# A change to a kernel

A Trainium2 kernel in Tile for eight cores. Each change is traced through the code before it is run; then its result is given, and at the end why.

## The inputs

From the reference program:

~~~python
D_MODEL = 1024
BATCH = 1
SEQ = 256
DEPTH = 2
HEAD_DIM = 64
N_HEADS = D_MODEL // HEAD_DIM
H_DSA = N_HEADS // 2
H_FOX = N_HEADS - H_DSA
D_LATENT = D_MODEL // 8
H_IDX = 8
D_IDX = 64
TOPK_MAX = 256
Q_BLOCK = 128
D_FF = ((8 * D_MODEL // 3 + 127) // 128) * 128
N_BUCKETS = 32
MAX_DISTANCE = 128
EPS = 1e-6
NEG = -1e30
kernel_name = 'hybrid_dsa_fox_macaron'
_drawn_inputs = setup_float32
def setup_float32(seed: int = 0) -> dict:
    key = jax.random.key(0)
    ks = jax.random.split(key, 20)
    in_width = H_DSA * HEAD_DIM + D_LATENT + H_IDX * D_IDX + D_IDX + H_IDX + 3 * H_FOX * HEAD_DIM + H_FOX
    f32 = jnp.float32
    def nrm(k, shape, fan_in):
        return jax.random.normal(k, shape, f32) * (fan_in ** -0.5)
    def gain(k, shape):
        return 1.0 + 0.05 * jax.random.normal(k, shape, f32)
    return {
        'x': jax.random.normal(ks[0], (BATCH, SEQ, D_MODEL), f32),
        'ffn1_norm': gain(ks[1], (DEPTH, D_MODEL)),
        'ffn1_gate': nrm(ks[2], (DEPTH, D_MODEL, D_FF), D_MODEL),
        'ffn1_up': nrm(ks[3], (DEPTH, D_MODEL, D_FF), D_MODEL),
        'ffn1_down': nrm(ks[4], (DEPTH, D_FF, D_MODEL), D_FF),
        'mix_norm': gain(ks[5], (DEPTH, D_MODEL)),
        'w_in': nrm(ks[6], (DEPTH, D_MODEL, in_width), D_MODEL),
        'b_forget': 2.0 + 3.0 * jax.random.uniform(ks[7], (DEPTH, H_FOX), f32),
        'ckv_norm': gain(ks[8], (DEPTH, D_LATENT)),
        'w_uk': nrm(ks[9], (DEPTH, D_LATENT, H_DSA, HEAD_DIM), D_LATENT),
        'w_uv': nrm(ks[10], (DEPTH, D_LATENT, H_DSA, HEAD_DIM), D_LATENT),
        'w_out': nrm(ks[11], (DEPTH, D_MODEL, D_MODEL), D_MODEL),
        'ffn2_norm': gain(ks[12], (DEPTH, D_MODEL)),
        'ffn2_gate': nrm(ks[13], (DEPTH, D_MODEL, D_FF), D_MODEL),
        'ffn2_up': nrm(ks[14], (DEPTH, D_MODEL, D_FF), D_MODEL),
        'ffn2_down': nrm(ks[15], (DEPTH, D_FF, D_MODEL), D_FF),
        'rel_bias': 0.5 * jax.random.normal(ks[16], (N_BUCKETS, H_DSA), f32),
        'final_norm': gain(ks[17], (D_MODEL,)),
    }
def setup_float32(seed=0):
    import zlib
    import numpy as np
    out = dict(_drawn_inputs(seed))
    spreads = {}
    factors = {}
    for name, (base, spread) in spreads.items():
        noise = np.random.default_rng([zlib.crc32(name.encode()), seed]).standard_normal(out[name].shape)
        drawn = base * np.exp(spread * noise) if base else spread * noise
        out[name] = __import__('jax').numpy.asarray(drawn.astype(out[name].dtype))
    for name, factor in factors.items():
        out[name] = (out[name] * factor).astype(out[name].dtype)
    return out
def setup_inputs():
    return {k: jnp.asarray(v).astype(jnp.bfloat16) for k, v in setup_float32(0).items()}
~~~

## The kernel

This version passes the check below. Lines that stand in the diff are not repeated here, as marked.

~~~python
import math
import ml_dtypes
import numpy as np
import concourse.bass as bass
from concourse import mybir
dt = mybir.dt
ALU = mybir.AluOpType
ACT = mybir.ActivationFunctionType
AX = mybir.AxisListType
BF, F32 = dt.bfloat16, dt.float32
NCORE = 8
D = 1024
S = 256
L = 2
FF = 2816
FC = FF // NCORE
KC = D // 128
EPS = 1e-6
NEG = -1e30
TAKEN = -3e38
TOPK = 64
GROUPS = [list(range(NCORE))]
def input_shard_spec():
    ax = ("core_a", "core_b", "hbm")
    return {
        "ffn1_gate": (None, None, ax),
        "ffn1_up": (None, None, ax),
        "ffn1_down": (None, ax, None),
        "ffn2_gate": (None, None, ax),
        "ffn2_up": (None, None, ax),
        "ffn2_down": (None, ax, None),
    }
def _bucket(dist):
    n = np.maximum(dist, 0)
    nf = np.maximum(n, 1).astype(np.float32)
    large = 16 + (np.log(nf / np.float32(16)) / np.float32(math.log(128 / 16)) * np.float32(16)).astype(np.int32)
# ... lines 37 to 49 stand in the diff
    onehot[_bucket(255 - j)[past], j[past]] = 1.0
# ... lines 51 to 64 stand in the diff
    with (
        tc.sbuf_pool(name="const", bufs=1) as cp,
        tc.sbuf_pool(name="weights", bufs=1) as wp,
        tc.sbuf_pool(name="recv", bufs=1) as rp,
        tc.sbuf_pool(name="work", bufs=2) as kp,
        tc.psum_pool(name="psum", bufs=1) as pp,
    ):
        def ctile(shape, dtype, name, pool=cp):
# ... lines 73 to 200 stand in the diff
                inc = cc.remote_dma_broadcast_einops(dst, src, remote_sem=sem, repeat="R p f -> S p R f")
                cc.wait_inc(sem, inc, acquire=[dst])
            def scatter(dst, src):
# ... lines 204 to 249 stand in the diff
                        for k in ks:
                            n = 128 if k < 2 else 96
                            for i in range(4):
                                c = b * 4 + i
                                pe.matmul(
                                    pd[b][:, i, :], Dn[0:n, k, c * 128 : c * 128 + 128], act[0:n, k, :],
                                    start=(k == 0 and i == 0), stop=(k == 2), skip_group_check=True,
                                )
# ... lines 258 to 269 stand in the diff
                nm = wk([128, 1], F32, name + "nm")
                ve.tensor_reduce(nm[:], pl[:, 0:n], AX.X, ALU.max, negate=True)
                p = wk([128, 256], BF, name + "p")
                sm = wk([128, 1], F32, name + "sm")
                ac.activation(p[:, 0:n], pl[:, 0:n], ACT.Exp, bias=nm[:], accum_out=sm[:])
                rs = wk([128, 1], F32, name + "rs")
# ... lines 276 to 310 stand in the diff
                ac.activation(fa[:], pc[0:1, :], ACT.Abs, bias=W["bf"][:])
# ... lines 312 to 439 stand in the diff
~~~

## The check

Each version is built for the chip and then run in the instruction-level simulator with its race detector on. The run must end, and the outputs must be finite and agree with the reference within bounds. A version can fail by a data race, a semaphore race, a deadlock, NaN or inf, wrong values, a read of memory that it has not written, or a refusal by the build. The simulator fills memory that was never written with NaN and refuses most reads of bytes that still belong to an earlier tile. Tile gives a tile its slot at its first write; tiles of one tag take their slots in the order in which the code first writes them, while other ready work may be reordered; a deadlock over slots is found when the kernel is built.

## Change 1, to the kernel above

~~~diff
--- before.py
+++ after.py
@@ -37,13 +37,17 @@
     return np.where(n < 16, n, np.minimum(large, 31))
 def _tables():
     bf = ml_dtypes.bfloat16
-    c128 = np.zeros((128, 128 + 128 + 128 + 128), np.float32)
+    c128 = np.zeros((128, 512), np.float32)
     c128[:, 0:128] = np.eye(128)
     c128[:, 128:256] = 1.0
     q, s = np.arange(128)[:, None], np.arange(128)[None, :]
     c128[:, 256:384] = np.where(s <= q, 0.0, NEG)
     c128[0:16, 384:512] = np.repeat(np.eye(16), 8, axis=1)
-    sel = np.repeat(np.eye(16), 8, axis=0).astype(np.float32)
+    row = np.arange(128)
+    par, qr, pair = row // 64, row % 64 // 4, row % 4
+    f32 = np.zeros((128, 144), np.float32)
+    f32[row, qr] = 1.0
+    f32[2 * pair + par, 16 + row] = 1.0
     j = np.arange(384)
     onehot = np.zeros((33, 384), np.float32)
     past = j <= 255
@@ -51,14 +55,14 @@
     onehot[32, ~past] = NEG
     t = 128 + 16 * np.arange(8)[:, None, None] + np.arange(16)[None, :, None]
     masks = np.where(np.arange(256)[None, None, :] <= t, 0.0, NEG).astype(np.float32)
-    return c128.astype(bf), sel, onehot.astype(bf), masks
+    return c128.astype(bf), f32, onehot.astype(bf), masks
 def kernel(tc, ins, outs):
     nc = tc.nc
     x, out = ins["x"], outs[0]
     pe, ve, ac, po, sy = nc.tensor, nc.vector, nc.scalar, nc.gpsimd, nc.sync
-    t128, tsel, tone, tmask = _tables()
+    t128, tf32, tone, tmask = _tables()
     c128_d = nc.inline_tensor(t128, name="c128")
-    sel_d = nc.inline_tensor(tsel, name="csel")
+    f32_d = nc.inline_tensor(tf32, name="cf32")
     one_d = nc.inline_tensor(tone, name="conehot")
     mask_d = nc.inline_tensor(tmask, name="cmask")
     pid = sy.partition_id()
@@ -73,128 +77,129 @@
             return pool.tile(shape, dtype, name=name, tag=name)
         def wk(shape, dtype, name, bufs=2):
             return kp.tile(shape, dtype, name=name, tag=name, bufs=bufs)
-        def bank(shape, dtype=F32):
-            return pp.tile(shape, dtype, name="bank", tag="bank", bufs=6)
+        BUFS = {"gu": 3, "dn": 2, "m": 3}
+        def bank(tag, shape, dtype=F32):
+            return pp.tile(shape, dtype, name=tag, tag=tag, bufs=BUFS[tag])
         xo = ctile([16, 2, D], BF, "xo")
         sy.dma_start(out=xo[:], in_=x[0].rearrange("(two p) d -> p two d", two=2)[bass.ds(pid * 16, 16)])
         c128 = ctile([128, 512], BF, "c128")
         sy.dma_start(out=c128[:], in_=c128_d[:, :])
         ident, ones, maskf, selT = c128[:, 0:128], c128[:, 128:256], c128[:, 256:384], c128[0:16, 384:512]
-        names = ["ffn1_norm", "mix_norm", "ffn2_norm"]
-        gains = {}
-        for n in names:
-            g = ctile([128, L, KC], BF, "g_" + n)
-            with nc.allow_non_contiguous_dma(reason="small"):
-                ac.dma_start(out=g[:], in_=ins[n].rearrange("l (c p) -> p l c", p=128))
-            gf = ctile([128, L, KC], F32, "gf_" + n)
-            ve.tensor_scalar(gf[:], g[:], 32.0, None, ALU.mult)
-            gains[n] = gf
-        g = ctile([128, 1, KC], BF, "g_fin")
-        with nc.allow_non_contiguous_dma(reason="small"):
-            ac.dma_start(out=g[:, 0, :], in_=ins["final_norm"].rearrange("(c p) -> p c", p=128))
-        gf = ctile([128, 1, KC], F32, "gf_fin")
-        ve.tensor_scalar(gf[:], g[:], 32.0, None, ALU.mult)
-        gains["final"] = gf
-        sel = ctile([128, 16], F32, "sel")
-        ac.dma_start(out=sel[:], in_=sel_d[:, :])
-        win = ctile([33, 272], BF, "win")
-        sy.dma_start(out=win[:], in_=one_d[:, bass.ds(112 - pid * 16, 272)])
-        masks = ctile([16, 256], F32, "masks")
-        sy.dma_start(out=masks[:], in_=mask_d[bass.ds(pid, 1), :, :].squeeze(0))
+        graw = ctile([56, 128], BF, "graw")
+        for i, n in enumerate(("ffn1_norm", "mix_norm", "ffn2_norm")):
+            ac.dma_start(out=graw[i * 16 : i * 16 + 16, :], in_=ins[n].rearrange("l (c p) -> (l c) p", p=128))
+        ac.dma_start(out=graw[48:56, :], in_=ins["final_norm"].rearrange("(c p) -> c p", p=128))
+        gains = ctile([128, 7, KC], F32, "gains")
+        f32c = ctile([128, 144], F32, "f32c")
+        ac.dma_start(out=f32c[:], in_=f32_d[:, :])
+        sel, headsel = f32c[:, 0:16], f32c[0:8, 16:144]
         relw = ctile([33, 31 * 8], BF, "relw")
         po.memset(relw[:], 0.0)
         po.memset(relw[32:33, 120:128], 1.0)
         ac.dma_start(out=relw[0:32, 120:128], in_=ins["rel_bias"][:, :])
-        negone = ctile([1, 128], F32, "negone")
+        negone, posone = ctile([1, 128], F32, "negone"), ctile([1, 128], F32, "posone")
         po.memset(negone[:], -1.0)
-        epsd, epsc = ctile([128, 1], F32, "epsd"), ctile([128, 1], F32, "epsc")
-        po.memset(epsd[:], D * EPS)
-        po.memset(epsc[:], 128 * EPS)
-        posone = ctile([1, 128], F32, "posone")
         po.memset(posone[:], 1.0)
+        one8 = ctile([8, 1], F32, "one8")
+        po.memset(one8[:], 1.0)
+        chunks = []
+        def load(ns, out_, in_):
+            with nc.allow_non_contiguous_dma(reason="columns of a weight"):
+                chunks.append((ns, sy.dma_start(out=out_, in_=in_)))
         def load_ffn(l, which):
             G = ctile([128, KC * FC + 32], BF, f"G{l}{which}", wp)
             U = ctile([128, KC * FC + 32], BF, f"U{l}{which}", wp)
             Dn = ctile([128, 3, D], BF, f"D{l}{which}", wp)
             po.memset(G[:, KC * FC:], 0.0)
             po.memset(U[:, KC * FC:], 0.0)
-            for t, n in ((G, "gate"), (U, "up")):
-                sy.dma_start(
-                    out=t[:, 0 : KC * FC].rearrange("p (c f) -> p c f", c=KC),
-                    in_=ins[f"ffn{which}_{n}"][l].rearrange("(c p) f -> p c f", p=128),
-                )
+            for k in range(0, KC, 4):
+                for t, n in ((G, "gate"), (U, "up")):
+                    load(
+                        1077,
+                        t[:, k * FC : (k + 4) * FC].rearrange("p (c f) -> p c f", c=4),
+                        ins[f"ffn{which}_{n}"][l].rearrange("(c p) f -> p c f", p=128)[:, k : k + 4, :],
+                    )
             dsrc = ins[f"ffn{which}_down"][l]
-            sy.dma_start(out=Dn[:, 0:2, :], in_=dsrc[0:256].rearrange("(k p) f -> p k f", p=128))
-            sy.dma_start(out=Dn[0:96, 2, :], in_=dsrc[256:352])
+            load(795, Dn[:, 0, :], dsrc[0:128])
+            load(795, Dn[:, 1, :], dsrc[128:256])
+            load(596, Dn[0:96, 2, :], dsrc[256:352])
             return G, U, Dn
         def load_mix(l):
             W = {}
             w = ins["w_in"][l].rearrange("(c p) f -> p c f", p=128)
-            for n, width in (("a", 128), ("b", 128), ("c", 128), ("g", 192)):
+            for n, width in (("qi", 512), ("kw", 72), ("a", 128), ("c", 128), ("g", 192)):
                 W[n] = ctile([128, KC, width], BF, f"W{n}{l}", wp)
             po.memset(W["c"][:, :, 0:64], 0.0)
-            with nc.allow_non_contiguous_dma(reason="narrow columns"):
-                sy.dma_start(out=W["a"][:, :, 0:64], in_=w[:, :, bass.ds(640 + pid * 64, 64)])
-                sy.dma_start(out=W["a"][:, :, 64:128], in_=w[:, :, bass.ds(pid * 64, 64)])
-                sy.dma_start(out=W["c"][:, :, 0:1], in_=w[:, :, bass.ds(2760 + pid, 1)])
-                sy.dma_start(out=W["c"][:, :, 32:33], in_=w[:, :, bass.ds(1216 + pid, 1)])
-                sy.dma_start(out=W["c"][:, :, 64:128], in_=w[:, :, bass.ds(1736 + pid * 64, 64)])
-                sy.dma_start(out=W["b"][:, :, 0:64], in_=w[:, :, 1152:1216])
-                sy.dma_start(out=W["b"][:, :, 64:128], in_=w[:, :, bass.ds(1224 + pid * 64, 64)])
-                sy.dma_start(out=W["g"][:, :, 0:128], in_=w[:, :, 512:640])
-                sy.dma_start(out=W["g"][:, :, 128:192], in_=w[:, :, bass.ds(2248 + pid * 64, 64)])
-                ukr = ctile([128, 128], BF, f"ukr{l}", wp)
-                po.memset(ukr[:, 0:64], 0.0)
-                sy.dma_start(out=ukr[:, 64:128], in_=ins["w_uk"][l].rearrange("c h d -> c (h d)")[:, bass.ds(pid * 64, 64)])
-                bfg = ctile([1, 1], BF, f"bf{l}", wp)
-                sy.dma_start(out=bfg[:], in_=ins["b_forget"][l : l + 1, bass.ds(pid, 1)])
-                gc = ctile([128, 128], BF, f"gc{l}", wp)
-                sy.dma_start(out=gc[:], in_=ins["ckv_norm"][l : l + 1, :].to_broadcast([128, 128]))
-            uv = ctile([128, 512], BF, f"uv{l}", wp)
-            sy.dma_start(out=uv[:], in_=ins["w_uv"][l].rearrange("c h d -> c (h d)"))
-            wo = ctile([128, 8, D], BF, f"wo{l}", wp)
-            src = ins["w_out"][l]
-            sy.dma_start(out=wo[0:64], in_=src[0:512].rearrange("(h d) f -> d h f", h=8))
-            sy.dma_start(out=wo[64:128], in_=src[512:1024].rearrange("(h d) f -> d h f", h=8))
-            W["uv"], W["wo"] = uv, wo
-            pt = bank([128, 128], BF)
-            pe.transpose(pt[:], ukr[:], ident)
-            uk = ctile([128, 128], BF, f"uk{l}", wp)
-            ve.tensor_copy(uk[64:128, :], pt[64:128, :])
-            W["uk"] = uk
-            bff = ctile([1, 1], F32, f"bff{l}", wp)
-            ve.tensor_copy(bff[:], bfg[:])
-            W["bf"] = bff
-            gcf = ctile([128, 128], F32, f"gcf{l}", wp)
-            ve.tensor_scalar(gcf[:], gc[:], math.sqrt(128.0), None, ALU.mult)
-            W["gc"] = gcf
+            for k in range(0, KC, 4):
+                load(1589, W["qi"][:, k : k + 4, :], w[:, k : k + 4, 640:1152])
+            load(820, W["kw"][:], w[:, :, 1152:1224])
+            load(728, W["a"][:, :, 0:64], w[:, :, bass.ds(pid * 64, 64)])
+            load(728, W["a"][:, :, 64:128], w[:, :, bass.ds(1224 + pid * 64, 64)])
+            load(448, W["c"][:, :, 0:1], w[:, :, bass.ds(2760 + pid, 1)])
+            load(728, W["c"][:, :, 64:128], w[:, :, bass.ds(1736 + pid * 64, 64)])
+            load(1456, W["g"][:, :, 0:128], w[:, :, 512:640])
+            load(728, W["g"][:, :, 128:192], w[:, :, bass.ds(2248 + pid * 64, 64)])
+            ukr = ctile([128, 128], BF, f"ukr{l}", wp)
+            po.memset(ukr[:, 64:128], 0.0)
+            load(91, ukr[:, 0:64], ins["w_uk"][l].rearrange("c h d -> c (h d)")[:, bass.ds(pid * 64, 64)])
+            bfg = ctile([1, 1], BF, f"bf{l}", wp)
+            load(10, bfg[:], ins["b_forget"][l : l + 1, bass.ds(pid, 1)])
+            gc = ctile([128, 128], BF, f"gc{l}", wp)
+            load(182, gc[:], ins["ckv_norm"][l : l + 1, :].to_broadcast([128, 128]))
+            W["uv"] = ctile([128, 512], BF, f"uv{l}", wp)
+            load(364, W["uv"][:], ins["w_uv"][l].rearrange("c h d -> c (h d)"))
+            W["wo"] = wo = ctile([128, 8, D], BF, f"wo{l}", wp)
+            for i in range(2):
+                for k in range(0, 8, 4):
+                    load(
+                        1589,
+                        wo[64 * i : 64 * i + 64, k : k + 4],
+                        ins["w_out"][l][512 * i + 64 * k : 512 * i + 64 * k + 256].rearrange("(h d) f -> d h f", h=4),
+                    )
+            def finish():
+                pt = bank("m", [128, 128], BF)
+                pe.transpose(pt[:], ukr[:], ident)
+                W["uk"] = ctile([128, 128], BF, f"uk{l}", wp)
+                ve.tensor_copy(W["uk"][0:64, :], pt[0:64, :])
+                W["bf"] = ctile([1, 1], F32, f"bff{l}", wp)
+                ve.tensor_copy(W["bf"][:], bfg[:])
+                W["gc"] = ctile([128, 128], F32, f"gcf{l}", wp)
+                ve.tensor_scalar(W["gc"][:], gc[:], math.sqrt(128.0), None, ALU.mult)
+            W["finish"] = finish
             return W
-        weights = {}
-        for l in range(L):
-            weights[l, 1] = load_ffn(l, 1)
-            weights[l, "mix"] = load_mix(l)
-            weights[l, 2] = load_ffn(l, 2)
-        pb = bank([128, 256])
-        for q in range(16):
-            pe.matmul(pb[:], relw[:, (15 - q) * 8 : (15 - q) * 8 + 128], win[:, 15 - q : 271 - q], start=(q == 0), stop=(q == 15))
-        bias = ctile([128, 256], BF, "bias")
-        ve.tensor_copy(bias[:], pb[:])
+        weights = {(0, 1): load_ffn(0, 1)}
+        win = ctile([33, 272], BF, "win")
+        sy.dma_start(out=win[:], in_=one_d[:, bass.ds(112 - pid * 16, 272)])
+        masks = ctile([16, 256], F32, "masks")
+        sy.dma_start(out=masks[:], in_=mask_d[bass.ds(pid, 1), :, :].squeeze(0))
+        weights[0, "mix"] = load_mix(0)
+        upfront = len(chunks)
+        weights[0, 2] = load_ffn(0, 2)
+        weights[1, 1] = load_ffn(1, 1)
+        weights[1, "mix"] = load_mix(1)
+        weights[1, 2] = load_ffn(1, 2)
+        queue = chunks[upfront:]
+        def feed(inst, ns):
+            while queue and ns > 0:
+                t, d = queue.pop(0)
+                ns -= t
+                tc.add_manual_dep(
+                    d.ins, inst.ins.name, mybir.DependencyInfo(mybir.DependencyClass.Sync, mybir.DependencyReason.DATA),
+                    reason="paced load",
+                )
+        pg_ = bank("m", [128, 56], BF)
+        pe.transpose(pg_[:], graw[:], ident[0:56, 0:56])
+        ve.tensor_scalar(gains[:].rearrange("p n c -> p (n c)"), pg_[:], 32.0, None, ALU.mult)
         shared = []
         def rbuf(shape, name):
             t = ctile(shape, BF, name, rp)
             shared.append(t[:])
             return t
-        RB = {}
-        for hf in range(2):
-            ag, rs = rbuf([128, 8, 128], f"ag{hf}"), rbuf([128, 8, 128], f"rs{hf}")
-            RB["ag0", hf] = RB["fin", hf] = ag
-            for l in range(L):
-                for st in ("f1", "mx", "f2"):
-                    RB[l, st, "rs", hf], RB[l, st, "ag", hf] = rs, ag
-                RB[l, "q", hf] = rbuf([128, 8, 32], f"qr{l}{hf}")
-                RB[l, "o", hf] = rbuf([128, 8, 16], f"or{l}{hf}")
-        nsem = 2 * (1 + 2 * 7)
-        with tc.collective(replica_groups=GROUPS, shared_outs=shared, sems=nsem) as cc:
+        AG = [rbuf([128, 8, 128], f"ag{X}") for X in range(2)]
+        RS = [rbuf([128, 8, 128], f"rs{X}") for X in range(2)]
+        QL = [[rbuf([128, 8, 16], f"ql{l}{X}") for X in range(2)] for l in range(L)]
+        OB = [[rbuf([128, 8, 16], f"or{l}{X}") for X in range(2)] for l in range(L)]
+        with tc.collective(replica_groups=GROUPS, shared_outs=shared, sems=2 * (1 + 7 * L)) as cc:
             free = list(cc.sems)
             def gather(dst, src):
                 sem = free.pop()
@@ -204,46 +209,55 @@
                 sem = free.pop()
                 inc = cc.remote_dma_broadcast_einops(dst, src, remote_sem=sem, rearrange="R p S f -> S p R f")
                 cc.wait_inc(sem, inc, acquire=[dst])
-            def norm(h, gain, hn):
+            def norm(h, gain):
                 sq = wk([128, KC, 16], BF, "sq")
                 ac.activation(sq[:], h[:], ACT.Square)
                 hg = wk([128, KC, 16], F32, "hg")
-                po.tensor_tensor(hg[:], h[:], gain.unsqueeze(2).to_broadcast([128, KC, 16]), ALU.mult)
-                st = bank([128, 16])
+                ve.tensor_tensor(hg[:], h[:], gains[:, gain].unsqueeze(2).to_broadcast([128, KC, 16]), ALU.mult)
+                st = bank("m", [128, 16])
                 for c in range(KC):
                     pe.matmul(st[:], ones, sq[:, c, :], start=(c == 0), stop=(c == KC - 1))
-                lg = wk([128, 16], F32, "lg")
-                ac.activation(lg[:], st[:], ACT.Ln, bias=epsd[:])
+                ms = wk([128, 16], F32, "ms")
+                ve.tensor_scalar(ms[:], st[:], D * EPS, None, ALU.add)
                 rstd = wk([128, 16], F32, "rstd")
-                ac.activation(rstd[:], lg[:], ACT.Exp, scale=-0.5)
-                ve.tensor_tensor(hn, hg[:], rstd[:].unsqueeze(1).to_broadcast([128, KC, 16]), ALU.mult)
-            def norm_gather(h, gain, dst):
-                hn = wk([128, KC, 16], BF, "hn")
-                norm(h, gain, hn[:])
-                gather(dst[:], hn[:].rearrange("p c t -> p (c t)"))
-            def view(ag):
-                return ag[:].rearrange("p r (c t) -> p r c t", c=KC)
-            def ffn(h, ag, W, rs):
+                po.tensor_scalar(rstd[:], ms[:], -0.5, None, ALU.pow)
+                hn = wk([128, KC, 16], BF, "hn", 4)
+                ve.tensor_tensor(hn[:], hg[:], rstd[:].unsqueeze(1).to_broadcast([128, KC, 16]), ALU.mult)
+                return hn
+            def norm_gather(h, gain, X):
+                hn = norm(h, gain)
+                gather(AG[X][:], hn[:].rearrange("p c t -> p (c t)"))
+                return hn
+            def view(X):
+                return AG[X][:].rearrange("p r (c t) -> p r c t", c=KC)
+            def ffn(h, X, W, budget, by_row=False):
                 G, U, Dn = W
-                hv = view(ag)
-                pg = bank([128, 384])
-                pu = bank([128, 384])
+                hv = view(X)
+                rs = RS[X]
                 act = wk([128, 3, 128], BF, "act")
-                e = wk([128, 3, 128], F32, "e")
-                s = wk([128, 3, 128], F32, "s")
+                gu = [bank("gu", [128, 2, 128]) for _ in range(3)]
+                def project(j, c):
+                    o = c * FC + j * 128
+                    m = pe.matmul(gu[j][:, 0, :], G[:, o : o + 128], hv[:, :, c, :], start=(c == 0), stop=(c == KC - 1), skip_group_check=True)
+                    pe.matmul(gu[j][:, 1, :], U[:, o : o + 128], hv[:, :, c, :], start=False, stop=(c == KC - 1), skip_group_check=True)
+                    return m
+                if by_row:
+                    for c in range(KC):
+                        for j in range(3):
+                            first = project(j, c)
                 for j in range(3):
+                    if not by_row:
+                        for c in range(KC):
+                            m = project(j, c)
+                            if j == 0 and c == 0:
+                                feed(m, budget)
                     n = 128 if j < 2 else 96
-                    cs = slice(j * 128, j * 128 + 128)
-                    for t, w in ((pg, G), (pu, U)):
-                        for c in range(KC):
-                            o = c * FC + j * 128
-                            pe.matmul(t[:, cs], w[:, o : o + 128], hv[:, :, c, :], start=(c == 0), stop=(c == KC - 1))
-                    ac.activation(e[0:n, j, :], pg[0:n, cs], ACT.Exp, scale=-1.0)
-                    ve.tensor_scalar(e[0:n, j, :], e[0:n, j, :], 1.0, None, ALU.add)
-                    ve.reciprocal(e[0:n, j, :], e[0:n, j, :])
-                    ve.tensor_tensor(s[0:n, j, :], pg[0:n, cs], e[0:n, j, :], ALU.mult)
-                    ve.tensor_tensor(act[0:n, j, :], s[0:n, j, :], pu[0:n, cs], ALU.mult)
-                pd = [bank([128, 4, 128]), bank([128, 4, 128])]
+                    t = wk([128, 128], F32, "tanh", 3)
+                    ac.activation(t[0:n], gu[j][0:n, 0, :], ACT.Tanh, scale=0.5)
+                    s = wk([128, 128], F32, "sg", 3)
+                    ve.scalar_tensor_tensor(s[0:n], t[0:n], 1.0, gu[j][0:n, 0, :], ALU.add, ALU.mult)
+                    ve.tensor_tensor(act[0:n, j, :], s[0:n], gu[j][0:n, 1, :], ALU.mult)
+                pd = [bank("dn", [128, 4, 128]), bank("dn", [128, 4, 128])]
                 dn = wk([128, 8, KC, 16], BF, "dn")
                 for ks in ((0, 1), (2,)):
                     for b in range(2):
@@ -258,12 +272,14 @@
                 for b, eng in ((0, ac.copy), (1, ve.tensor_copy)):
                     eng(dn[:].rearrange("p s c t -> p c s t")[:, b * 4 : b * 4 + 4], pd[b][:].rearrange("p c (s t) -> p c s t", s=8))
                 scatter(rs[:], dn[:].rearrange("p s c t -> p s (c t)"))
-                ps = bank([128, 128])
+                ps = bank("m", [128, 128])
                 for r in range(8):
-                    pe.matmul(ps[:], ident, rs[:, r, :], start=(r == 0), stop=(r == 7))
+                    m = pe.matmul(ps[:], ident, rs[:, r, :], start=(r == 0), stop=(r == 7))
+                    if r == 0:
+                        feed(m, budget)
                 hn = wk([128, KC, 16], F32, "h", 4)
                 ve.scalar_tensor_tensor(
-                    hn[:].rearrange("p c t -> p (c t)"), ps[:], 0.5, h[:].rearrange("p c t -> p (c t)"), ALU.mult, ALU.add
+                    hn[:].rearrange("p c t -> p (c t)"), ps[:], 0.25, h[:].rearrange("p c t -> p (c t)"), ALU.mult, ALU.add
                 )
                 return hn
             def softmax_t(pl, n, name):
@@ -276,35 +292,66 @@
                 ve.reciprocal(rs[:], sm[:])
                 pn = wk([128, 256], BF, name + "pn")
                 ve.tensor_scalar(pn[:, 0:n], p[:, 0:n], rs[:], None, ALU.mult)
-                pt = bank([128, 256], BF)
+                pt = bank("m", [128, 256], BF)
                 for k in range(n // 128):
                     pe.transpose(pt[:, k * 128 : k * 128 + 128], pn[:, k * 128 : k * 128 + 128], ident)
                 ps = wk([128, 256], BF, name + "pt")
                 ve.tensor_copy(ps[:, 0:n], pt[:, 0:n])
                 return ps
-            def mix(h, ag, W, kv, X, l):
+            def mix(h, hn, W, kv, X, l):
                 n = 128 * (X + 1)
                 cols = slice(X * 128, X * 128 + 128)
-                hv = view(ag)
-                QR, O = RB[l, "q", X], RB[l, "o", X]
-                pa = bank([128, 128])
+                hv = view(X)
+                tv = lambda a: a.rearrange("p (s t) -> p s t", s=8)
+                pq4 = bank("m", [128, 16, 4])
+                for j in range(4):
+                    for c in range(KC):
+                        pe.matmul(pq4[:, :, j], W["qi"][:, c, 128 * j : 128 * j + 128], hn[:, c, :], start=(j == 0 and c == 0), stop=(c == KC - 1), skip_group_check=True)
+                pw8 = bank("m", [8, 16])
+                for c in range(KC):
+                    pe.matmul(pw8[:], W["kw"][:, c, 64:72], hn[:, c, :], start=(c == 0), stop=(c == KC - 1))
+                qi = wk([128, 64], BF, "qi")
+                ac.copy(qi[:], pq4[:].rearrange("p t j -> p (t j)"))
+                z = wk([8, 128], F32, "z")
+                ve.tensor_tensor(
+                    z[:].rearrange("p (a t j) -> p a t j", a=2, t=16), headsel.rearrange("p (a t j) -> p a t j", a=2, t=16),
+                    pw8[:].unsqueeze(1).unsqueeze(3).to_broadcast([8, 2, 16, 4]), ALU.mult,
+                )
+                pw = bank("m", [128, 1])
+                pe.matmul(pw[:], z[:], one8[:], start=True, stop=True)
+                wcol = wk([128, 1], F32, "wcol")
+                ac.copy(wcol[:], pw[:])
+                pk = bank("m", [72, 128])
+                for c in range(KC):
+                    m = pe.matmul(pk[:], W["kw"][:, c, :], hv[:, :, c, :], start=(c == 0), stop=(c == KC - 1))
+                    if c == 0:
+                        feed(m, 2200)
+                ve.tensor_copy(kv["ki"][0:64, cols], pk[0:64, :])
+                ac.copy(kv["ki"][64:128, cols], pk[0:64, :])
+                prel = bank("m", [128, 256])
+                for a in range(2):
+                    hp = slice(64 * a, 64 * a + 64)
+                    pe.matmul(prel[hp, 0:n], qi[hp, :], kv["ki"][hp, 0:n], start=True, stop=True)
+                rw = wk([128, 256], F32, "rw")
+                ve.tensor_scalar(rw[:, 0:n], prel[:, 0:n], 0.0, wcol[:], ALU.max, ALU.mult)
+                psc = bank("m", [16, 256])
+                pe.matmul(psc[:, 0:n], sel, rw[:, 0:n], start=True, stop=True)
+                work = wk([16, 256], F32, "work")
+                ve.tensor_tensor(work[:, 0:n], psc[:, 0:n], masks[:, 256 - n : 256], ALU.add)
+                pa = bank("gu", [128, 128])
                 for c in range(KC):
                     pe.matmul(pa[:], W["a"][:, c, :], hv[:, :, c, :], start=(c == 0), stop=(c == KC - 1))
-                pc = bank([128, 128])
+                pc = bank("gu", [128, 128])
                 for c in range(KC):
                     pe.matmul(pc[:], W["c"][:, c, :], hv[:, :, c, :], start=(c == 0), stop=(c == KC - 1))
-                QS = wk([128, 8, 2, 16], BF, "QS")
-                po.memset(QS[64:128, :, 1, :], 0.0)
-                tv = lambda a: a.rearrange("p (s t) -> p s t", s=8)
                 qa = wk([128, 128], BF, "qa")
-                ve.tensor_scalar(qa[64:128, :], pa[64:128, :], 0.125, None, ALU.mult)
-                ac.copy(QS[0:64, :, 1, :], tv(pa[0:64, :]))
-                ac.copy(QS[64:65, :, 1, :], tv(pc[32:33, :]))
-                pl = bank([128, 128])
-                pe.matmul(pl[:], W["uk"][64:128, :], qa[64:128, :], start=True, stop=True)
-                ve.tensor_copy(QS[:, :, 0, :], tv(pl[:]))
-                scatter(QR[:], QS[:].rearrange("p s k t -> p s (k t)"))
-                ve.tensor_copy(kv["fk"][64:128, cols], pc[64:128, :])
+                ac.mul(qa[:], pa[:], 0.125)
+                pl = bank("gu", [128, 128])
+                pe.matmul(pl[:], W["uk"][0:64, :], qa[0:64, :], start=True, stop=True)
+                QS = wk([128, 8, 16], BF, "QS")
+                ac.copy(QS[:], tv(pl[:]))
+                scatter(QL[l][X][:], QS[:])
+                ac.copy(kv["fk"][64:128, cols], pc[64:128, :])
                 fm = wk([1, 128], F32, "fm")
                 ve.tensor_scalar(fm[:], pc[0:1, :], W["bf"][:], 0.0, ALU.add, ALU.min)
                 fa = wk([1, 128], F32, "fa")
@@ -312,128 +359,113 @@
                 fe = wk([1, 128], F32, "fe")
                 ac.activation(fe[:], fa[:], ACT.Exp, scale=-1.0)
                 fl = wk([1, 128], F32, "fl")
+                ac.preload_act_table_set("natural_log_exp_and_others")
                 ac.activation(fl[:], fe[:], ACT.Ln, bias=1.0)
                 lf = wk([1, 128], F32, "lf")
-                ve.tensor_tensor(lf[:], fm[:], fl[:], ALU.subtract)
+                po.tensor_tensor(lf[:], fm[:], fl[:], ALU.subtract)
                 init = 0.0 if X == 0 else kv["cum"][0:1, 127:128]
                 ve.tensor_tensor_scan(kv["cum"][0:1, cols], posone[:], lf[:], init, ALU.mult, ALU.add)
-                pb_ = bank([128, 128])
-                for c in range(KC):
-                    pe.matmul(pb_[:], W["b"][:, c, :], hv[:, :, c, :], start=(c == 0), stop=(c == KC - 1))
-                ve.tensor_copy(kv["ki"][0:64, cols], pb_[0:64, :])
-                fq = wk([128, 128], BF, "fq")
-                ve.tensor_scalar(fq[64:128, :], pb_[64:128, :], 0.125, None, ALU.mult)
                 hc = wk([128, KC, 128], BF, "hc")
-                ve.tensor_copy(hc[:].rearrange("p c (r t) -> p c r t", r=8), hv.rearrange("p r c t -> p c r t"))
-                pgc = bank([128, 192])
+                ac.copy(hc[:].rearrange("p c (r t) -> p c r t", r=8), hv.rearrange("p r c t -> p c r t"))
+                pgc = bank("dn", [128, 192])
                 for c in range(KC):
                     pe.matmul(pgc[:], hc[:, c, :], W["g"][:, c, :], start=(c == 0), stop=(c == KC - 1))
                 junk = wk([128, 128], BF, "junk")
                 ss = wk([128, 1], F32, "ss")
                 ac.activation(junk[:], pgc[:, 0:128], ACT.Square, accum_out=ss[:])
                 rc = wk([128, 1], F32, "rc")
-                lc = wk([128, 1], F32, "lc")
-                ac.activation(lc[:], ss[:], ACT.Ln, bias=epsc[:])
-                ac.activation(rc[:], lc[:], ACT.Exp, scale=-0.5)
+                po.tensor_scalar(rc[:], ss[:], 128 * EPS, -0.5, ALU.add, ALU.pow)
                 ve.scalar_tensor_tensor(kv["c"][:, X, :], pgc[:, 0:128], rc[:], W["gc"][:], ALU.mult, ALU.mult)
                 ac.copy(kv["v"][:, X, :], pgc[:, 128:192])
-                pct = bank([128, 128], BF)
+                pct = bank("m", [128, 128], BF)
                 pe.transpose(pct[:], kv["c"][:, X, :], ident)
                 ac.copy(kv["ct"][:, cols], pct[:])
-                qv = wk([128, 2, 128], BF, "qv")
-                ve.tensor_copy(qv[:].rearrange("p k (t r) -> p k r t", r=8), QR[:].rearrange("p r (k t) -> p k r t", k=2))
-                pw = bank([128, 1])
-                pe.matmul(pw[:], qv[64:65, 1, :], ones[64:65, 0:1], start=True, stop=True)
-                wcol = wk([128, 1], F32, "wcol")
-                ac.copy(wcol[:], pw[:])
-                prel = bank([128, 256])
-                pe.matmul(prel[:, 0:n], qv[0:64, 1, :], kv["ki"][0:64, 0:n], start=True, stop=True)
-                rw = wk([128, 256], F32, "rw")
-                ve.tensor_scalar(rw[:, 0:n], prel[:, 0:n], 0.0, wcol[:], ALU.max, ALU.mult)
-                psc = bank([16, 256])
-                pe.matmul(psc[:, 0:n], sel[:], rw[:, 0:n], start=True, stop=True)
-                work = wk([16, 256], F32, "work")
-                ve.tensor_tensor(work[:, 0:n], psc[:, 0:n], masks[:, 256 - n : 256], ALU.add)
                 m8 = wk([16, 8], F32, "m8")
                 for r in range(TOPK // 8):
                     ve.max(m8[:], work[:, 0:n])
-                    ve.match_replace(work[:, 0:n], m8[:], work[:, 0:n], TAKEN)
+                    m = ve.match_replace(work[:, 0:n], m8[:], work[:, 0:n], TAKEN)
+                    if r % 2 == 1:
+                        feed(m, 1000)
                 mb = wk([16, 256], BF, "mb")
                 ve.tensor_scalar(mb[:, 0:n], work[:, 0:n], -2e38, NEG, ALU.is_gt, ALU.mult)
-                pf = bank([128, 256])
-                pe.matmul(pf[:, 0:n], fq[64:128, :], kv["fk"][64:128, 0:n], start=True, stop=False)
+                pf = bank("dn", [128, 256])
+                pe.matmul(pf[:, 0:n], qa[64:128, :], kv["fk"][64:128, 0:n], start=True, stop=False)
                 pe.matmul(pf[:, 0:n], negone[:], kv["cum"][0:1, 0:n], start=False, stop=False)
                 pe.matmul(pf[:, n - 128 : n], ident, maskf, start=False, stop=True)
                 pt = softmax_t(pf, n, "f")
-                pvf = bank([128, 128])
+                pvf = bank("m", [128, 128])
                 for k in range(X + 1):
                     pe.matmul(pvf[64:128, :], kv["v"][:, k, :], pt[:, k * 128 : k * 128 + 128], start=(k == 0), stop=(k == X))
                 FS = wk([128, 8, 16], BF, "FS")
                 ac.copy(FS[64:128], tv(pvf[64:128, :]))
+                O = OB[l][X]
                 scatter(O[64:128], FS[64:128])
-                pq = bank([128, 256])
-                pe.matmul(pq[:, 0:n], qv[:, 0, :], kv["ct"][:, 0:n], start=True, stop=False)
+                qv = wk([128, 128], BF, "qv")
+                ac.copy(qv[:].rearrange("p (t r) -> p r t", r=8), QL[l][X][:])
+                pq = bank("dn", [128, 256])
+                pe.matmul(pq[:, 0:n], qv[:], kv["ct"][:, 0:n], start=True, stop=False)
                 pe.matmul(pq[:, 0:n], ident, bias[:, 256 - n : 256], start=False, stop=False)
                 pe.matmul(pq[:, 0:n], selT, mb[:, 0:n], start=False, stop=True)
                 pt = softmax_t(pq, n, "d")
-                pol = bank([128, 128])
+                pol = bank("m", [128, 128])
                 for k in range(X + 1):
                     pe.matmul(pol[:], kv["c"][:, k, :], pt[:, k * 128 : k * 128 + 128], start=(k == 0), stop=(k == X))
                 ol = wk([128, 128], BF, "ol")
                 ve.tensor_copy(ol[:], pol[:])
-                po_ = bank([64, 8, 16])
+                po_ = bank("m", [64, 8, 16])
+                olv = ol[:].rearrange("c (t h) -> c h t", h=8)
                 for hh in range(8):
-                    pe.matmul(po_[:, hh, :], W["uv"][:, hh * 64 : hh * 64 + 64], ol[:].rearrange("c (t h) -> c h t", h=8)[:, hh, :], start=True, stop=True)
+                    pe.matmul(po_[:, hh, :], W["uv"][:, hh * 64 : hh * 64 + 64], olv[:, hh, :], start=True, stop=True)
                 ve.tensor_copy(O[0:64], po_[:])
-                pw_ = bank([128, KC, 16])
+                pw_ = bank("m", [128, KC, 16])
                 for hh in range(8):
                     for c in range(KC):
                         pe.matmul(
                             pw_[:, c, :], W["wo"][:, hh, c * 128 : c * 128 + 128], O[:, hh, :],
                             start=(hh == 0 and c == 0), stop=(hh == 7), skip_group_check=True,
                         )
-                hn = wk([128, KC, 16], F32, "h", 4)
-                ve.tensor_tensor(hn[:], pw_[:], h[:], ALU.add)
-                return hn
-            hs = []
+                out_ = wk([128, KC, 16], F32, "h", 4)
+                ve.tensor_tensor(out_[:], pw_[:], h[:], ALU.add)
+                return out_
+            hs, hns = [], [None, None]
             for X in range(2):
-                pt = bank([128, KC, 16], BF)
+                pt = bank("m", [128, KC, 16], BF)
                 for c in range(KC):
                     pe.transpose(pt[:, c, :], xo[:, X, c * 128 : c * 128 + 128], ident[0:16, 0:16])
                 h = wk([128, KC, 16], F32, "h", 4)
                 ve.tensor_copy(h[:], pt[:])
                 hs.append(h)
-            for X in range(2):
-                norm_gather(hs[X], gains["ffn1_norm"][:, 0, :], RB["ag0", X])
-            ags = [RB["ag0", 0], RB["ag0", 1]]
+                norm_gather(h, 0, X)
+            pb = bank("m", [128, 256])
+            for q in range(16):
+                pe.matmul(pb[:], relw[:, (15 - q) * 8 : (15 - q) * 8 + 128], win[:, 15 - q : 271 - q], start=(q == 0), stop=(q == 15))
+            bias = ctile([128, 256], BF, "bias")
+            ve.tensor_copy(bias[:], pb[:])
             for l in range(L):
                 last = l == L - 1
                 for X in range(2):
-                    hs[X] = ffn(hs[X], ags[X], weights[l, 1], RB[l, "f1", "rs", X])
-                    norm_gather(hs[X], gains["mix_norm"][:, l, :], RB[l, "f1", "ag", X])
+                    hs[X] = ffn(hs[X], X, weights[l, 1], 1500 if l else 0, by_row=(l == 0 and X == 0))
+                    hns[X] = norm_gather(hs[X], 2 + l, X)
+                W = weights[l, "mix"]
+                W["finish"]()
                 kv = {
-                    "ki": wk([128, 256], BF, "ki"), "fk": wk([128, 256], BF, "fk"), "ct": wk([128, 256], BF, "ct"),
-                    "c": wk([128, 2, 128], BF, "ckv"), "v": wk([128, 2, 64], BF, "v"), "cum": wk([1, 256], F32, "cum"),
+                    "ki": wk([128, 256], BF, "ki", 1), "fk": wk([128, 256], BF, "fk", 1), "ct": wk([128, 256], BF, "ct", 1),
+                    "c": wk([128, 2, 128], BF, "ckv", 1), "v": wk([128, 2, 64], BF, "v", 1), "cum": wk([1, 256], F32, "cum", 1),
                 }
                 for X in range(2):
-                    hs[X] = mix(hs[X], RB[l, "f1", "ag", X], weights[l, "mix"], kv, X, l)
-                    norm_gather(hs[X], gains["ffn2_norm"][:, l, :], RB[l, "mx", "ag", X])
+                    hs[X] = mix(hs[X], hns[X], W, kv, X, l)
+                    norm_gather(hs[X], 4 + l, X)
                 for X in range(2):
-                    hs[X] = ffn(hs[X], RB[l, "mx", "ag", X], weights[l, 2], RB[l, "f2", "rs", X])
+                    hs[X] = ffn(hs[X], X, weights[l, 2], 1500)
                     if not last:
-                        norm_gather(hs[X], gains["ffn1_norm"][:, l + 1, :], RB[l, "f2", "ag", X])
-                    else:
-                        y = wk([128, KC, 16], BF, "y")
-                        norm(hs[X], gains["final"][:, 0, :], y[:])
-                        fin = RB["fin", X]
-                        gather(fin[:], y[:].rearrange("p c t -> p (c t)"))
-                        py = bank([128, D], BF)
-                        fc = wk([128, KC, 128], BF, "hc")
-                        ve.tensor_copy(fc[:].rearrange("p c (r t) -> p c r t", r=8), view(fin).rearrange("p r c t -> p c r t"))
-                        for c in range(KC):
-                            pe.transpose(py[:, c * 128 : c * 128 + 128], fc[:, c, :], ident)
-                        yt = wk([128, D], BF, "yt")
-                        ve.tensor_copy(yt[:], py[:])
-                        sy.dma_start(out=out[0, X * 128 : X * 128 + 128, :], in_=yt[:])
-                if not last:
-                    ags = [RB[l, "f2", "ag", 0], RB[l, "f2", "ag", 1]]
+                        norm_gather(hs[X], 1, X)
+                        continue
+                    norm_gather(hs[X], 6, X)
+                    fc = wk([128, KC, 128], BF, "hc")
+                    ac.copy(fc[:].rearrange("p c (r t) -> p c r t", r=8), view(X).rearrange("p r c t -> p c r t"))
+                    py = bank("dn", [128, D], BF)
+                    for c in range(KC):
+                        pe.transpose(py[:, c * 128 : c * 128 + 128], fc[:, c, :], ident)
+                    yt = wk([128, D], BF, "yt")
+                    ve.tensor_copy(yt[:], py[:])
+                    sy.dma_start(out=out[0, X * 128 : X * 128 + 128, :], in_=yt[:])
~~~

### Trace

1. The hunks in order.
 - Tables: `sel` becomes `f32` [128,144], holding selector and head selector.
 - PSUM tag `bank` (6) becomes `gu` 3, `dn` 2, `m` 3. Gains go through a transpose of `graw`.
 - Weight loads are cut into chunks, with `qi` and `kw` added and `b` dropped; `uk` moves to partitions 0:64.
 - `feed` ties later loads to compute instructions.
 - Receive buffers become `AG`, `RS`, `QL`, `OB`.
 - `norm` uses `ALU.pow` on Pool; `ffn` uses Tanh and 0.25.
 - `mix` computes index queries locally and no longer scatters them; `kv` tags get bufs 1.

2. PSUM space. 3+2+3 is 8 banks. The largest tiles are `pd` [128,4,128] F32 and `py` [128,1024] BF, both 2048 bytes. Eight banks of 2 KiB hold them.

3. Does `gu` accumulate correctly with one start per bank? At c=0, `gu[j][:, 0, :]` has start=True, clearing the bank's bits in all quadrants; U then writes with start=False onto clear bits and overwrites. At c=4 and c=7 both add. With `by_row` the three j's lie in three banks, so no start clears another's sum. The Trainium skill's PSUM page gives this rule: `first_mm` clears the whole bank's bits, and a later write onto a clear bit overwrites. `pq4[:, :, j]` starts only at j=0, c=0; j=1..3 address other columns, whose bits are clear. It closes.

4. FFN numbers. `s` is (tanh(g/2)+1)·g = 2·g·sigmoid(g); the final factor is 0.25 instead of 0.5, so the two cancel. For c=7, j=2, columns 2720:2848 reach the 32 padded columns, set by `po.memset(G[:, KC * FC:], 0.0)`. The half loads cover 0:1408 and 1408:2816. Only 96 rows of j=2 are used.

5. Gains. `graw` rows 0..15, 16..31, 32..47 and 48..55 are all written; the transpose gives [128,56], viewed as [7,8]. Indices 0, 1, 2+l, 4+l and 6 match ffn1 by layer, mix, ffn2 and final. The pow takes `ms` from SBUF, after VectorE evacuated `st`, so Pool touches no PSUM. The same holds for `rc` from `ss` and for `lf`.

6. Index scores. Column 128j+p of `qi` is head 2j+p//64, dim p%64. `qi[64a+d, 4t+j]` therefore gives `prel` row 64a+4t+j. The table has par=row//64, qr=row%64//4=t, pair=row%4=j; `f32[2 * pair + par, 16 + row]` is head 2j+a. Row 0 is head 0, t 0; row 70 is head 2·2+1=5, t 1; row 127 is head 7, t 15. `z` multiplies by `pw8` [8,16] broadcast to [8,2,16,4], and `one8` sums heads. Columns 1152:1224 are key 64 plus weight 8, so 64:72 are the weights. `hn` carries the core's own 16 tokens, the rows that `masks` was built for.

7. Do the two matmuls into `prel` collide? For a=0 rows 0:64 write partitions 0:64; for a=1 rows 64:128 write 64:128. These are different row tiles in one bank, which Tile does not separate. The skill's PSUM page measures the collision of different row tiles of one tiling mode within one bank and quadrant; here the quadrants are {0,1} and {2,3}. The vendor sentence it cites is broader, naming the bank alone. `pf` is the closer case: `qa[64:128]` and then `negone` on row 0 write the same partitions, and the kernel that passes has that pair in `fq` and `negone`. The quadrant split keeps `prel` apart by the measured rule; some doubt stays over the broader wording.

8. Remaining mix operands. `uk[0:64]` comes from `ukr[:, 0:64]` transposed, and `qa[0:64]` is the sparse query from `W["a"][:, :, 0:64]` (columns pid·64). `qa[64:128]` is 1224+pid·64, the fox query, scaled 0.125 once. `W["c"]` columns 0:64 are zeroed, then column 0 and 64:128 loaded; nothing reads row 32 now. `ki[64:128]` is written by `ac.copy(kv["ki"][64:128, cols], pk[0:64, :])` before its read. `QL` is [p, head, t] and `qv` places it at 8t+r, matching `selT` and `bias`. Every byte has a writer under its name.

9. Can a paced load wait on its own consumer? Chunk costs: an FFN is 4×1077, 795, 795, 596.
 - Layer 0 ffn1 has budget 0 and pops none.
 - Mix X=0: 2200 pops three (1077·2 leaves 46). The four 1000s pop U4; Dn0 and Dn1; Dn2 and the next G0; U0. Layer 0 ffn2 is then wholly attached before its use.
 - Mix X=1: G4, U4, Dn0; then Dn1 and Dn2; `qi`; `qi`; `kw` and one `a`. Layer 1 ffn1 is complete.
 - Layer 0 ffn2 X=0: second `a` and both `c`; both `g`. X=1: `ukr`, `bf`, `gc`, `uv`, first `wo`; second `wo`.
 - Layer 1 ffn1 X=0: third and fourth `wo`. X=1: G0, U0; G4, U4 of the last ffn2.
 - Layer 1 mix X=0: 795+795+596=2186 under 2200, and the queue is empty.
 Every chunk hangs on an instruction earlier in the code than its first reader, so no cycle arises in either direction of the edge.

10. Slot order. In mix, `m` first runs `pq4`, `pw8`, `pw`, `pk`, `prel`, `psc`, and each fourth tile waits for one already read out by instructions that need no later `m` tile. `pa`, `pc`, `pl` fill the three `gu` slots. `pgc`, `pf`, `pq` use two `dn` slots, with `pgc` read out before `pq`. `kv` with bufs 1 waits in layer 1 only for layer 0's readers. `hn` has four slots, and the fifth writer, after mix X=0, reuses one whose gather is long past. No loop of waits appears.

11. Can a remote gather overwrite `AG[X]` while a core still reads it? The gather after mix follows `O` from all cores. `FS` depends on `pa`, `pc` and `hc` through `pf` and `pvf`, but not by data on `pk`, which also reads `hv`. `pk` comes earlier in the code on TensorE than `pf`, and matmuls complete in program order by the skill's TensorE page, so a completed `pvf` implies a completed `pk` unless the scheduler moved `pk` behind it. `pk` is ready from the same gather and holds the earlier priority. `RS` is reused only after a gather that needed its `ps` read.

12. Semaphores: 2 first gathers, then per layer and half 2+3+2=7, so 2+28=30 pops against `2 * (1 + 7 * L)`=30.

13. SBUF: `qi` adds 8192 bytes and `kw` 1152 per layer; `b` and the doubled `kv` go. Summed: weights 70144+70528, recv 10240, work about 46450, const about 9820, near 207200 of about 212,800. It fits, with more than 5 KiB left.

14. Weighing. No certain fault was met. The riskiest new access is the read of `AG` by `pk`, closed by TensorE order before `pf` and `scatter(O[64:128], FS[64:128])`; next come `prel`'s two row tiles, kept apart by quadrant. Small doubt remains over Pool's pow and the preload call, on which the Trainium skill does not say. The forecast is a pass.

Verdict before the run: it passes the check (chance of passing: 73 in 100).

### Result

The version was refused by the build.

~~~text
AssertionError: tensor_scalar on nc.gpsimd: op0=pow and op1=bypass must each be one of bypass, add, subtract, mult, max, min, is_equal, is_gt, is_ge, is_le, is_lt, the Pool engine's TENSOR_SCALAR op set (neuron-cc: NCC_IXCG966 "Instruction engine check failed (Pool)"; a bit-vector op pair is a Vector-engine-only form there, NCC_IBIR766). not_equal and the bit-vector ops run on nc.vector.tensor_scalar; divide, pow, mod and abs_max on neither engine's tensor_scalar
~~~

## Trying a fix

The message refuses a `tensor_scalar` on `nc.gpsimd` with op0=pow and op1=bypass. That pair is the line in `norm`, `po.tensor_scalar(rstd[:], ms[:], -0.5, None, ALU.pow)`, which the change put in place of Ln and Exp on ScalarE. The allowed Pool set has no pow, and the message excludes pow from the Vector engine's `tensor_scalar` too, so moving the line there cures nothing. The second printed use, `po.tensor_scalar(rc[:], ss[:], 128 * EPS, -0.5, ALU.add, ALU.pow)` in `mix`, would be refused next, as op0=add and op1=pow. A repair has to supply (value + eps) to the power -0.5 by other instructions. Exp of -0.5 times Ln gives it, as in the passing kernel. `ms` already holds the eps; `rc` gets it here by a separate add.

~~~diff
--- before.py
+++ after.py
@@ -221,5 +221,6 @@
                 ve.tensor_scalar(ms[:], st[:], D * EPS, None, ALU.add)
                 rstd = wk([128, 16], F32, "rstd")
-                po.tensor_scalar(rstd[:], ms[:], -0.5, None, ALU.pow)
+                ac.activation(ms[:], ms[:], ACT.Ln)
+                ac.activation(rstd[:], ms[:], ACT.Exp, scale=-0.5)
                 hn = wk([128, KC, 16], BF, "hn", 4)
                 ve.tensor_tensor(hn[:], hg[:], rstd[:].unsqueeze(1).to_broadcast([128, KC, 16]), ALU.mult)
@@ -375,5 +376,7 @@
                 ac.activation(junk[:], pgc[:, 0:128], ACT.Square, accum_out=ss[:])
                 rc = wk([128, 1], F32, "rc")
-                po.tensor_scalar(rc[:], ss[:], 128 * EPS, -0.5, ALU.add, ALU.pow)
+                ve.tensor_scalar(rc[:], ss[:], 128 * EPS, None, ALU.add)
+                ac.activation(rc[:], rc[:], ACT.Ln)
+                ac.activation(rc[:], rc[:], ACT.Exp, scale=-0.5)
                 ve.scalar_tensor_tensor(kv["c"][:, X, :], pgc[:, 0:128], rc[:], W["gc"][:], ALU.mult, ALU.mult)
                 ac.copy(kv["v"][:, X, :], pgc[:, 128:192])
~~~

Both pows are gone, and the new operations all stand in the passing kernel. Working in place on `ms` and `rc` adds no tile, so the space total and the slot order stay as they were. Both arguments of Ln are positive. More activation table switches arise, which the build places itself. The risk left is a second fault hidden by this refusal: the preload call, the paced loads' manual dependencies, or the reuse of `AG` across cores. Chance of passing: 70 in 100.

The patched version passed the check.

The pass confirms that both powers build and give values within bounds; it was not run on a chip, and neither hunk was tested alone. The patch cures the fault. It gives up the move of the two powers from ScalarE to Pool.

## Why change 1 failed

The deciding rule comes from the message: each op of a Pool `tensor_scalar` is judged alone, whatever memory its operands lie in. A legal add beside the pow therefore does not save `rc`. Before the change nothing of this form was in these lines: `norm` and `mix` took their powers with `ACT.Ln` and `ACT.Exp`, with the eps in the bias tiles `epsd` and `epsc`.

On a chip. The build refuses this version, so no program exists and nothing reaches a chip.

The trace in hindsight. Step 5 went wrong. It took up the new pow and checked only memory: "The pow takes `ms` from SBUF, after VectorE evacuated `st`, so Pool touches no PSUM." Whether the operation itself is legal for a Pool tensor_scalar was never asked, and `rc` and `lf` were closed with "The same holds". Step 14 then named a "Small doubt" over "Pool's pow" and still forecast a pass.

The printed code gave the warning. In the removed lines Pool ran a mult `tensor_tensor` and memsets, so `ALU.pow` on `po.tensor_scalar` was a new pair of engine and operation at both places. The patched version's pass bears out that the rest of the change holds in the check.

Step 11 rests the order of `pk` before `pvf` on priority, which Tile does not promise. The tag `m` gives that order instead: `pct`, first written before `pvf`, needs a slot freed by `pk`, `prel` or `psc`, and none of these is freed before `pk` is complete.

To carry over. When a change moves arithmetic to a Pool `tensor_scalar`, check each of its two ops against the Pool op set in the message, apart from whether the operands are in SBUF; pow is outside that set, and the message refuses it on the Vector engine's `tensor_scalar` as well.
